# A change to a kernel

A Trainium2 kernel in raw Bass. Each change is traced through the code before it is run; then its result is given, and at the end why.

## The inputs

From the reference program:

~~~python
D_MODEL = 2048
BATCH = 1
SEQ = 256
DEPTH = 1
CHUNK = 64
EPS = 1e-6
ATTN_HEADS = 16
ATTN_KV_HEADS = 2
ATTN_HEAD_DIM = 64
ATTN_GROUP = ATTN_HEADS // ATTN_KV_HEADS
ATTN_WIDTH = ATTN_HEADS * ATTN_HEAD_DIM
ATTN_KV_WIDTH = ATTN_KV_HEADS * ATTN_HEAD_DIM
WINDOW = 128
WINDOW_CHUNKS = WINDOW // CHUNK
HG_WIDTH = D_MODEL - ATTN_WIDTH
HG_EXPAND = 128
HG_HEADS = HG_WIDTH // HG_EXPAND
HG_KEY_DIM = HG_EXPAND
HG_VAL_DIM = HG_WIDTH // HG_HEADS
HG_KEY_WIDTH = HG_HEADS * HG_KEY_DIM
D_MIX = ATTN_WIDTH + HG_WIDTH
D_FF = 5632
CONV_WIDTH = 3
SPLIT_SIZES = (ATTN_WIDTH, ATTN_KV_WIDTH, ATTN_KV_WIDTH, HG_KEY_WIDTH, HG_KEY_WIDTH, HG_WIDTH, HG_WIDTH)
SPLIT_POINTS = tuple(int(s) for s in np.cumsum(SPLIT_SIZES)[:-1])
D_IN_PROJ = int(sum(SPLIT_SIZES))
kernel_name = "hybrid_swa_hgrn2_convffn"
_drawn_inputs = setup_inputs
def setup_inputs(seed: int = 0) -> dict:
    key = jax.random.key(seed)
    ks = jax.random.split(key, 16)
    nrm = jax.random.normal
    return {
        "x": nrm(ks[0], (BATCH, SEQ, D_MODEL), jnp.float32),
        "attn_norm": 1.0 + 0.02 * nrm(ks[1], (DEPTH, D_MODEL), jnp.float32),
        "w_in": nrm(ks[2], (DEPTH, D_MODEL, D_IN_PROJ), jnp.float32) * D_MODEL ** -0.5,
        "q_norm": 1.0 + 0.02 * nrm(ks[3], (DEPTH, ATTN_HEAD_DIM), jnp.float32),
        "k_norm": 1.0 + 0.02 * nrm(ks[4], (DEPTH, ATTN_HEAD_DIM), jnp.float32),
        "attn_sinks": 0.5 * nrm(ks[5], (DEPTH, ATTN_HEADS), jnp.float32),
        "hg_lb_logits": 0.5 * nrm(ks[6], (DEPTH + 1, HG_KEY_WIDTH), jnp.float32),
        "hg_norm": 1.0 + 0.02 * nrm(ks[7], (DEPTH, HG_VAL_DIM), jnp.float32),
        "w_out": nrm(ks[8], (DEPTH, D_MIX, D_MODEL), jnp.float32) * D_MIX ** -0.5,
        "ffn_norm": 1.0 + 0.02 * nrm(ks[9], (DEPTH, D_MODEL), jnp.float32),
        "w_ffn_up": nrm(ks[10], (DEPTH, D_MODEL, 2 * D_FF), jnp.float32) * D_MODEL ** -0.5,
        "ffn_conv_w": nrm(ks[11], (DEPTH, CONV_WIDTH, 2 * D_FF), jnp.float32) * CONV_WIDTH ** -0.5,
        "ffn_conv_b": 0.01 * nrm(ks[12], (DEPTH, 2 * D_FF), jnp.float32),
        "w_ffn_down": nrm(ks[13], (DEPTH, D_FF, D_MODEL), jnp.float32) * D_FF ** -0.5,
    }
def setup_inputs(seed=0):
    import zlib
    import numpy as np
    out = dict(_drawn_inputs(seed))
    spreads = {}
    factors = {'attn_norm': 3.967,
     'q_norm': 8.0,
     'k_norm': 8.0,
     'attn_sinks': 8.0,
     'hg_norm': 6.236,
     'ffn_norm': 11.593,
     'ffn_conv_b': 24.499}
    for name, (base, spread) in spreads.items():
        noise = np.random.default_rng([zlib.crc32(name.encode()), seed]).standard_normal(out[name].shape)
        drawn = base * np.exp(spread * noise) if base else spread * noise
        out[name] = __import__('jax').numpy.asarray(drawn.astype(out[name].dtype))
    for name, factor in factors.items():
        out[name] = (out[name] * factor).astype(out[name].dtype)
    return out
~~~

## The kernel

This version passes the check below. Parts that the changes do not touch are left out, as marked.

~~~python
import concourse.bass as bass
from concourse import mybir
from contextlib import ExitStack
F32 = mybir.dt.float32
F32R = mybir.dt.float32r
I32 = mybir.dt.int32
ACT = mybir.ActivationFunctionType
ALU = mybir.AluOpType
AX = mybir.AxisListType.X
P = 128
D_MODEL, SEQ, CHUNK = 2048, 256, 64
EPS = 1e-6
HEADS, KV_HEADS, HEAD_DIM = 16, 2, 64
HG_HEADS, HG_DIM = 8, 128
D_FF, CONV = 5632, 3
KT = D_MODEL // P
KT_FF = D_FF // P
TT = SEQ // P
# ... lines 19 to 23 left out
GT = 512
# ... lines 25 to 28 left out
COL_HF = COL_HQ + HG_HEADS * HG_DIM
COL_HI = COL_HF + HG_HEADS * HG_DIM
COL_HG = COL_HI + HG_HEADS * HG_DIM
# ... lines 32 to 38 left out
OUT_GROUPS = D_MODEL // GT
COLUMN_TILES = [slice(0, HALF), slice(HALF, P)]
NARROW_TILES = [slice(k, k + NARROW) for k in range(0, P, NARROW)]
CHUNKS = KT // 4
Q_F0 = 1 + Q_GROUPS
QUADS_OUT = KT // 8
Q_OUT = Q_F0 + 4 * PAIRS
Q_UP = Q_OUT + QUADS_OUT * OUT_GROUPS
Q_DOWN = Q_UP + 2 * UP_GROUPS
DOWN_UNITS = KT_FF // 2
G_OUT = 0
G_UP = G_OUT + OUT_GROUPS
G_DOWN = G_UP + 2 * UP_GROUPS
# ... lines 52 to 57 left out
def hybrid_layer(nc, x, attn_norm, w_in, q_norm, k_norm, sinks, lb_logits, hg_norm, w_out,
                 ffn_norm, w_up, conv_w, conv_b, w_down, out):
    ctx = ExitStack()
    with ctx:
        def sb(name, shape, dt=F32):
            return ctx.enter_context(nc.sbuf_tensor(name, shape, dt))
        def sem(name):
            return ctx.enter_context(nc.semaphore(name))
# ... lines 66 to 75 left out
        ident = sb("ident", [P, P])
        head_mean = sb("head_mean", [P, P])
        all_mean = sb("all_mean", [P, P])
# ... lines 79 to 91 left out
        ss = sb("ss", [P, TT])
        ss_part = sb("ss_part", [P, TT, OUT_GROUPS])
        x_rms_row = sb("x_rms_row", [P, SEQ])
# ... lines 95 to 108 left out
        def sb_at(place, name, shape, dt=F32):
            size = 4
            for n in shape[1:]:
                size *= n
            start = place[0]
            place[0] += size
            place[0] += -place[0] % ROW
            assert place[0] <= place[1], name
            return nc.alloc_sbuf_tensor_at(name, shape, dt, offset=start)
        small = region("small_region", 8448)
        place = list(small)
        level_mask = sb_at(place, "level_mask", [P, NL - 1, TT, HALF])
        block_mask = sb_at(place, "block_mask", [P, TT, P])
        tile_start = sb_at(place, "tile_start", [P, 2 * SEQ])
        dist = sb_at(place, "dist", [P, KEYS])
        place = list(small)
        U = sb_at(place, "U", [P, 2, SEQ + 2])
        C = sb_at(place, "C", [P, 2, 2, SEQ])
        large = region("large_region", KT_FF * 2 * SEQ * 4)
        place = list(large)
        mix = sb_at(place, "mix", [P, KT, 2 * SEQ], F32R)
        FE = sb_at(place, "FE", [P, 2, SEQ])
        setup_place = list(place)
        QE = sb_at(place, "QE", [P, 2, SEQ])
        GE = sb_at(place, "GE", [P, TT, GC])
        OG = sb_at(place, "OG", [P, TT, 2, P])
        V = sb_at(place, "V", [P, TT, 2 * P])
        SG = sb_at(place, "SG", [P, 2 * SEQ])
        SQ = sb_at(place, "SQ", [P, 2 * SEQ])
        RS = sb_at(place, "RS", [P, 2 * SEQ])
        ST = sb_at(place, "ST", [P, 2, 3, P])
        shared = list(place)
        K = sb_at(place, "K", [P, 2, SEQ])
        LF = sb_at(place, "LF", [P, 2 * SEQ])
        B = sb_at(place, "B", [P, 2 * SEQ])
        XK = sb_at(place, "XK", [P, NL, 2 * SEQ])
        QB = sb_at(place, "QB", [P, 2 * SEQ])
        KB = sb_at(place, "KB", [P, 2 * SEQ])
        twice_centre = sb_at(place, "twice_centre", [P, 2 * SEQ // BLOCK])
        ahead_of_e = list(place)
        E = sb_at(place, "E", [P, NL + 1, 2, 2 * SEQ // 2])
        penalty = sb_at(ahead_of_e, "penalty", [P, PENALTIES, KEYS])
        place = list(setup_place)
        apart = sb_at(place, "apart", [P, KEYS])
        place = [large[0] + KT // 2 * 2 * SEQ * 4, large[0] + KT * 2 * SEQ * 4]
        kz = sb_at(place, "kz", [P, KV_HEADS * 2, SEQ])
        vt = sb_at(place, "vt", [P, 3, P])
        QN = sb_at(place, "QN", [P, 2, SEQ])
        PR = sb_at(place, "PR", [P, 4, KEYS])
        top = sb_at(place, "top", [P, 4, TT])
        place = list(setup_place)
        PT = sb_at(place, "PT", [P, 2, 2, 2, 2, P])
        exp_sink = sb("exp_sink", [P, 2, TT, 4])
# ... lines 162 to 168 stand in the diff
        loaded = [sem(f"loaded{i}") for i in range(RING)]
        units_hi = sem("units_hi")
        units_split = sem("units_split")
        units_used = sem("units_used")
        groups_evacuated = sem("groups_evacuated")
        x_loaded = [sem(f"x_loaded{t}") for t in range(TT)]
        second_gains_loaded = sem("second_gains_loaded")
        gains_loaded, small_loaded, conv_loaded = sem("gains_loaded"), sem("small_loaded"), sem("conv_loaded")
        ident_made, banks_cleared, mean_cleared, all_mean_made = (
            sem("ident_made"), sem("banks_cleared"), sem("mean_cleared"), sem("all_mean_made"))
        pool_done, masks_made, cols_made, params_made = (
            sem("pool_done"), sem("masks_made"), sem("cols_made"), sem("params_made"))
        setup_step, mask_step, dist_made = sem("setup_step"), sem("mask_step"), sem("dist_made")
        param_step, param_exp = sem("param_step"), sem("param_exp")
        rows_transposed, xk_cleared = sem("rows_transposed"), sem("xk_cleared")
# ... lines 184 to 191 stand in the diff
        att_squared, att_mean, att_ln, att_rs, k_normed = (
            sem("att_squared"), sem("att_mean"), sem("att_ln"), sem("att_rs"), sem("k_normed"))
        kz_made, v_transposed, vt_made = (
            sem("kz_made"), sem("v_transposed"), sem("vt_made"))
        scores_made, biased, max_made, top_made = (
            sem("scores_made"), sem("biased"), sem("max_made"), sem("top_made"))
        exp_made, p_transposed, pt_made, pv_made = (
            sem("exp_made"), sem("p_transposed"), sem("pt_made"), sem("pv_made"))
        sink_made, den_summed, den_inverted, p_scaled = (
            sem("sink_made"), sem("den_summed"), sem("den_inverted"), sem("p_scaled"))
        att_hi, att_lo = sem("att_hi"), sem("att_lo")
        sg_clamped, sg_exp, sg_ln, sg_made = (
            sem("sg_clamped"), sem("sg_exp"), sem("sg_ln"), sem("sg_made"))
        forget_scaled, forget_made, log_made, k_made, sum_made = (
            sem("forget_scaled"), sem("forget_made"), sem("log_made"), sem("k_made"), sem("sum_made"))
        exponents_made, decays_made, silu_q, q_scaled, silu_g = (
            sem("exponents_made"), sem("decays_made"), sem("silu_q"), sem("q_scaled"), sem("silu_g"))
        centre_made = sem("centre_made")
        halves_copied, halves_added = sem("halves_copied"), sem("halves_added")
        v_made, levels_made, st_written, st_turn, st_made, negated = (
            sem("v_made"), sem("levels_made"), sem("st_written"), sem("st_turn"), sem("st_made"),
            sem("negated"))
        o_made, o_squared, o_ln, o_rs = sem("o_made"), sem("o_squared"), sem("o_ln"), sem("o_rs")
        o_gated, o_turned, hg_hi, hg_lo = sem("o_gated"), sem("o_turned"), sem("hg_hi"), sem("hg_lo")
        u_cleared, tap2, tap1, tap0 = sem("u_cleared"), sem("tap2"), sem("tap1"), sem("tap0")
        silu_a, ab_made, gated_hi, gated_lo = (
            sem("silu_a"), sem("ab_made"), sem("gated_hi"), sem("gated_lo"))
        first_tile_done = sem("first_tile_done")
        last_added = sem("last_added")
        stored = sem("stored")
        w_in_v = w_in.rearrange("(k p) n -> p k n", p=P)
        w_ig_v = w_in[:, COL_HI:COL_HG + HG_HEADS * HG_DIM].rearrange("(k p) (a n) -> p k a n", p=P, a=2)
# ... lines 224 to 228 left out
        def pair_of(group):
            b = 2 * ((group + 1) % BANK_PAIRS)
            return bank[b], bank[b + 1]
        bank_x = [bank[4], bank[5], bank[6], bank[7], bank[1], bank[2], bank[3], bank[4]]
        X_BANKS = 7
        bank_rows = bank[5]
        bank_s, bank_p = bank[2:4], bank[4:6]
        low_banks, high_banks = [bank[0], bank[6]], [bank[1], bank[7]]
        banks_att = [high_banks if quad % 2 else low_banks for quad in range(Q_F0 + 1)]
        banks_o_att = [banks_att[3][0], banks_att[4][0], bank_s[0], bank_s[1]]
        bank_k_mean = bank[6]
# ... lines 240 to 244 left out
        bank_scores = [bank[2:4], bank[4:6]]
        bank_o = bank[4]
# ... lines 247 to 260 left out
        def _(sp):
# ... lines 262 to 284 left out
            sp.dma_start(sink[:, :], sinks.broadcast_to([P, HEADS])).then_inc(conv_loaded, 16)
# ... lines 286 to 301 left out
            with sp.Fori(0, OUT_GROUPS) as n:
# ... lines 303 to 305 left out
            with sp.Fori(0, UP_GROUPS) as g:
                load_channels(g * 2 + Q_UP, w_up_v, g * GC)
                load_channels(g * 2 + Q_UP + 1, w_up_v, g * GC + D_FF)
            with sp.Fori(0, OUT_GROUPS // 2) as m:
# ... lines 310 to 314 left out
        def _(pool):
# ... lines 316 to 320 left out
            pool.memset(ident[:, :], 0.0).then_inc(setup_step, 1)
            pool.wait_ge(setup_step, 1)
            pool.affine_select(out=ident[:, :], in_=ident[:, :], compare_op=ALU.not_equal, fill=1.0,
# ... lines 324 to 347 left out
            pool.memset(ST[:, :, :, :], 0.0).then_inc(masks_made, 1)
            def make_penalty(n):
                pool.tensor_scalar(penalty[:, n % PENALTIES, :], dist[:, :], 2.0 ** (-8.0 * (n + 1) / HEADS), None,
                                   ALU.mult).then_inc(penalties_made, 1)
            pool.wait_ge(dist_made, 4)
            for n in range(PENALTIES):
                make_penalty(n)
            pool.wait_ge(x_squared, 2 * TT)
            pool.memset(XK[:, :, :], 0.0).then_inc(xk_cleared, 1)
            for n in range(PENALTIES, HEADS):
                pool.wait_ge(biased, n - PENALTIES + 1)
                make_penalty(n)
        @block.scalar
        def _(act):
            act.dma_start(rows[0:KT, 0, :], attn_norm.rearrange("a (r c) -> (a r) c", c=P))\
                .then_inc(gains_loaded, 16)
            act.dma_start(rows[KT:2 * KT, 0, :], ffn_norm.rearrange("a (r c) -> (a r) c", c=P))\
                .then_inc(second_gains_loaded, 16)
            act.preload_act_table_set("natural_log_exp_and_others")
            def make_hi(quad, i):
                act.wait_ge(loaded[i], loads_until(quad) * 16)
                act.wait_ge(units_used, quad * RING + i + 1)
                act.copy(w_hi[:, i, :], raw[:, i, :]).then_inc(units_hi, 1)
            def inverse_rms(t, n):
                act.activation(ss[:, t:t + 1], ss[:, t:t + 1], ACT.Ln, scale=1.0 / D_MODEL,
# ... lines 373 to 382 stand in the diff
                    col = X_GAIN[1] + 4 * k + i
                    last = act.activation(hs[:, 4 * k + i, t * P:(t + 1) * P], out_b[:, i * P:(i + 1) * P],
                                          ACT.Identity, scale=cols[:, col:col + 1])
                last.then_inc(h_hi, 1)
            def first_hi(n):
                act.wait_ge(x_transposed, n + 1)
                for i in range(2):
                    tile = 2 * n + i
                    last = act.activation(hs[:, tile, 0:SEQ], bank_x[n][:, i * SEQ:(i + 1) * SEQ],
                                          ACT.Identity, scale=cols[:, X_GAIN[0] + tile:X_GAIN[0] + tile + 1])
                last.then_inc(h_hi, 1)
            def first_squares(t, half):
                c = slice(half * (D_MODEL // 2), (half + 1) * (D_MODEL // 2))
                act.activation(squares[:, t, c], xt[:, t, c], ACT.Square,
                               accum_out=ss_part[:, t, half:half + 1]).then_inc(x_squared, 1)
            act.wait_ge(cols_made, 1)
            first_hi(0)
            act.wait_ge(loaded[0], loads_until(0) * 16)
            act.copy(w_hi[:, 0, 0:HALF_UNIT], raw[:, 0, 0:HALF_UNIT]).then_inc(half_hi, 1)
            act.copy(w_hi[:, 0, HALF_UNIT:], raw[:, 0, HALF_UNIT:]).then_inc(units_hi, 1)
            first_hi(1)
            for k in range(1, CHUNKS):
                first_hi(2 * k)
                make_hi(0, k)
                first_hi(2 * k + 1)
            make_hi(1, 0)
            first_squares(0, 0)
            first_squares(0, 1)
            make_hi(1, 1)
            first_squares(1, 0)
            first_squares(1, 1)
            make_hi(1, 2)
            act.wait_ge(pool_done, 1)
# ... lines 416 to 430 stand in the diff
                act.activation(RS[:, 0:SEQ], bank_k_mean[:, 0:SEQ], ACT.Ln, bias=eps[:, :]).then_inc(att_ln, 1)
                act.wait_ge(att_ln, 1)
                act.activation(RS[:, 0:SEQ], RS[:, 0:SEQ], ACT.Exp, scale=-0.5).then_inc(att_rs, 1)
            def scale_of_queries(g):
                if g:
                    act.wait_ge(biased, g * 4)
                act.wait_ge(att_mean, g + 2)
                for t in range(TT):
                    last = act.activation(q_scale[:, :, t, :], head_means[g][:, :, t, :], ACT.Ln, bias=q_eps[:, t:t + 1])
                last.then_inc(att_ln, 1)
                act.wait_ge(att_ln, g + 2)
                act.activation(q_scale[:, :, :, :], q_scale[:, :, :, :], ACT.Exp, scale=-0.5).then_inc(att_rs, 1)
            act.wait_ge(w_in_taken, 1)
            act.activation(SQ[:, 0:SEQ], FE[:, 0, :], ACT.Square).then_inc(att_squared, 1)
            make_hi(2, 0)
            k_rms()
            act.wait_ge(v_transposed, 1)
            act.copy(vt[:, :, :].rearrange("p t c -> p (t c)"), bank_p[0][:, 0:3 * P]).then_inc(vt_made, 1)
            for i in range(1, RING):
                make_hi(2, i)
            def copy_halves(quad, n, banks):
                act.wait_ge(units_used, (quad + 2) * RING)
                if n == 0:
                    act.wait_ge(k_normed, 1)
# ... lines 455 to 458 left out
                for b in range(2):
                    act.copy(RS[:, b * SEQ:(b + 1) * SEQ], banks[b][:, SEQ:2 * SEQ]).then_inc(halves_copied, 1)
# ... lines 461 to 471 left out
            def copy_pt(g):
                if g >= 2:
                    act.wait_ge(pv_made, g - 1)
                for half in range(2):
                    act.wait_ge(p_transposed, g * 4 + half + 3)
                    act.copy(PT[:, g % 2, :, half, :, :].rearrange("p k a q -> p a k q"),
                             bank_p[half][:, :].rearrange("p (a k q) -> p a k q", a=2, k=2)).then_inc(pt_made, 1)
            def att_mix_hi(g):
                act.wait_ge(pv_made, g + 1)
                act.copy(mix[:, 2 * g:2 * g + 2, 0:SEQ], banks_o_att[g][:, :].rearrange("p (a t) -> p a t", a=2))\
# ... lines 482 to 503 left out
            def sigmoid_exp(taken, src):
                act.wait_ge(w_in_taken, taken)
                act.activation(SG[:, :], src, ACT.Exp, scale=-1.0).then_inc(sg_exp, 1)
            def hg_mix_hi(j):
                act.wait_ge(o_turned, j + 1)
                act.activation(mix[:, 2 * j + KT // 2:2 * j + 2 + KT // 2, 0:SEQ],
                               bank_o[:, :].rearrange("p (a t) -> p a t", a=2),
                               ACT.Identity, scale=cols[:, HG_GAIN:HG_GAIN + 1]).then_inc(hg_hi, 1)
            def sigmoid_rest(n):
# ... lines 513 to 515 left out
                act.activation(SG[:, :], SG[:, :], ACT.Exp, scale=-1.0).then_inc(sg_made, 1)
            def q_slot(j, quad, attention_ends=False):
# ... lines 518 to 523 left out
                for h in range(2):
                    act.activation(FE[:, h, :], SG[:, h * SEQ:(h + 1) * SEQ], ACT.Identity,
                                   scale=one_lb[:, bass.ds(j * 2 + h, 1)],
# ... lines 527 to 543 left out
            def i_slot(j, quad):
# ... lines 545 to 551 left out
                act.activation(KB[:, :], QB[:, :], ACT.Exp, scale=-0.5)
                act.activation(QB[:, :], QB[:, :], ACT.Exp, scale=0.5).then_inc(decays_made, 1)
# ... lines 554 to 559 left out
            def f_slot_of_next(j, quad, last=False):
                act.wait_ge(units_used, (quad + 1) * RING)
                for t in range(TT):
                    done = act.activation(V[:, t, :], bank_ig[j][t][:, OF_I], ACT.Identity, scale=ss[:, t:t + 1])
# ... lines 564 to 566 left out
                for t in range(TT):
                    done = act.activation(SG[:, t * GC:(t + 1) * GC], bank_ig[j][t][:, OF_G], ACT.Exp,
                                          scale=neg_ss[:, t:t + 1])
# ... lines 570 to 573 left out
                act.wait_ge(o_made, j + 1)
                for n in range(TT * 2):
                    done = act.activation(SQ[:, n * P:(n + 1) * P], bank_o[:, n * P:(n + 1) * P], ACT.Square,
                                          accum_out=o_ss[:, n:n + 1])
                done.then_inc(o_squared, 1)
                act.wait_ge(o_squared, j + 1)
                act.activation(o_ss[:, :], o_ss[:, :], ACT.Ln, scale=1.0 / HG_DIM, bias=eps[:, :])\
                    .then_inc(o_ln, 1)
                act.wait_ge(o_ln, j + 1)
                act.activation(o_ss[:, :], o_ss[:, :], ACT.Exp, scale=-0.5).then_inc(o_rs, 1)
                make_hi(quad + 1, 2)
                if not last:
                    copy_halves(quad, Q_GROUPS + 2 * j + 2, banks_f[j + 1])
                make_hi(quad + 1, 3)
            q_slot(0, Q_F0 + 1, attention_ends=True)
            for j in range(PAIRS - 1):
                i_slot(j, j * 4 + Q_F0 + 2)
                g_slot(j, j * 4 + Q_F0 + 3)
                f_slot_of_next(j, j * 4 + Q_F0 + 4)
                q_slot(j + 1, j * 4 + Q_F0 + 5)
            i_slot(PAIRS - 1, Q_OUT - 2)
            g_slot(PAIRS - 1, Q_OUT - 1)
            f_slot_of_next(PAIRS - 1, Q_OUT, last=True)
            hg_mix_hi(PAIRS - 1)
            def second_norm(n):
# ... lines 599 to 608 stand in the diff
                make_hi(Q_OUT + 2 * n + 1, 0)
                second_norm(n - 1)
                for i in range(1, RING):
                    make_hi(Q_OUT + 2 * n + 1, i)
                for i in range(RING):
                    make_hi(Q_OUT + 2 * n + 2, i)
            make_hi(Q_UP + 1, 0)
            second_norm(OUT_GROUPS - 1)
            make_hi(Q_UP + 1, 1)
# ... lines 618 to 624 stand in the diff
            make_hi(Q_UP + 1, 3)
            def last_tap(n, ab, g):
                act.wait_ge(groups_evacuated, n + BANK_PAIRS + G_UP + 1)
                for c in range(2):
                    col = g * 2 + ab * (N_CONV // 2) + c
                    act.activation(C[:, ab, c, :], U[:, c, 2:SEQ + 2], ACT.Identity,
                                   scale=cols[:, bass.ds(col + conv_col(2), 1)],
                                   bias=cols[:, bass.ds(col + C_BIAS, 1)]).then_inc(tap2, 1)
            def a_work(g, quad):
                make_hi(quad, 0)
                act.wait_ge(ab_made, g + FREE)
                last_tap(g * 2, 0, g)
                make_hi(quad, 1)
                act.wait_ge(tap0, g * 4 + 2)
                a = C[:, 0, :, :].rearrange("p c t -> p (c t)")
                act.activation(a, a, ACT.Silu).then_inc(silu_a, 1)
                for i in range(2, RING):
                    make_hi(quad, i)
            def b_work(g, quad):
                make_hi(quad, 0)
                last_tap(g * 2 + 1, 1, g)
                make_hi(quad, 1)
                make_hi(quad, 2)
                act.wait_ge(ab_made, g + 1 + FREE)
                act.copy(gated[:, bass.ds(g * 2, 2), 0:SEQ], C[:, 1, :, :]).then_inc(gated_hi, 1)
                make_hi(quad, 3)
            with act.Fori(0, UP_GROUPS - 1) as g:
                a_work(g, g * 2 + Q_UP + 2)
                b_work(g, g * 2 + Q_UP + 3)
# ... lines 654 to 659 left out
            for n in range(OUT_GROUPS):
# ... lines 661 to 665 left out
            c = slice((OUT_GROUPS - 1) * GT, OUT_GROUPS * GT)
# ... lines 667 to 669 left out
            act.wait_ge(stored, 16 * (OUT_GROUPS - 1 + TT))
        @block.vector
        def _(dve):
# ... lines 673 to 676 left out
            def evacuate(group, n, units, dst):
                dve.wait_ge(units_used, units + RING)
                b0, b1 = pair_of(group)
# ... lines 680 to 683 left out
                dve.tensor_tensor(dst, dst, x_rms_row[:, :].rearrange("p (c t) -> p c t", c=1)
                                  .broadcast_to([P, 2, SEQ]), ALU.mult).then_inc(groups_evacuated, 1)
# ... lines 686 to 705 left out
            def take(quad, src, dst):
                dve.wait_ge(units_used, (quad + 2) * RING)
                dve.tensor_tensor(dst, src[:, :].rearrange("p (a t) -> p a t", a=2),
                                  x_rms_row[:, :].rearrange("p (a t) -> p a t", a=1).broadcast_to([P, 2, SEQ]),
                                  ALU.mult).then_inc(w_in_taken, 1)
            def take_halves(n, banks, dst):
                add_halves(n, banks, dst).then_inc(halves_added, 1)
                dve.wait_ge(halves_added, n - Q_GROUPS + 1)
                dve.tensor_tensor(dst, dst,
                                  x_rms_row[:, :].rearrange("p (a t) -> p a t", a=1).broadcast_to([P, 2, SEQ]),
                                  ALU.mult).then_inc(w_in_taken, 1)
            def add_halves(n, banks, dst):
                for b in range(2):
                    dve.wait_ge(halves_copied, 2 * n + b + 1)
                    last = dve.tensor_tensor(dst[:, b, :], banks[b][:, 0:SEQ], RS[:, b * SEQ:(b + 1) * SEQ], ALU.add)
                return last
            dve.memset(all_mean[:, :], 1.0 / HG_DIM).then_inc(all_mean_made, 1)
            for b in (2, 3):
                last = dve.memset(bank[b][:, KEYS:], 0.0)
# ... lines 725 to 731 left out
            dve.tensor_copy(cols[:, 0:KT], bank[0][:, 0:KT]).then_inc(cols_made, 1)
# ... lines 733 to 741 left out
            for k in range(1, CHUNKS):
# ... lines 743 to 749 left out
            dve.tensor_scalar(later, far[first], float(CHUNK), None, ALU.add).then_inc(dist_made, 1)
# ... lines 751 to 762 left out
            dve.wait_ge(x_squared, 2 * TT)
            dve.tensor_reduce(ss[:, :], ss_part[:, :, 0:2], AX, ALU.add).then_inc(q_eps_from, 1)
            dve.wait_ge(q_eps_from, 1)
            dve.tensor_scalar(q_eps[:, :], ss[:, :], EPS / D_MODEL, EPS * EPS, ALU.mult, ALU.add).then_inc(x_summed, 1)
# ... lines 767 to 785 left out
            dve.wait_ge(row_made, 1)
            take(0, bank[0], FE[:, :, :])
# ... lines 788 to 801 left out
            def bias_and_max(g, pair):
# ... lines 803 to 824 left out
                dve.scalar_tensor_tensor(tops, tops, -1.0,
                                         neg_sink[:, first:first + 2].rearrange("p (h t) -> p h t", t=1)
                                         .broadcast_to([P, 2, TT]), ALU.mult, ALU.min).then_inc(top_made, 1)
            def scale_p(g, pair):
# ... lines 829 to 836 left out
                for h in (2 * pair, 2 * pair + 1):
                    p = PR[:, h, :].rearrange("p (t k) -> p t k", t=TT)
                    dve.tensor_tensor(p, p, den[:, g % 2, :, h:h + 1].broadcast_to([P, TT, P]), ALU.mult)\
# ... lines 840 to 873 left out
            def left_exponents(l):
                w = (LEVELS + [P])[l]
                b_left, _ = halves(B[:, :], w)
                r = b_left[:, :, w - 1:w].broadcast_to([P, SEQ // w, w])
                return dve.tensor_tensor(E[:, l, 0, :].rearrange("p (n w) -> p n w", w=w), r, b_left,
                                         ALU.subtract)
            def right_exponents(l):
                w = LEVELS[l]
                b_left, b_right = halves(B[:, :], w)
                r = b_left[:, :, w - 1:w].broadcast_to([P, SEQ // w, w])
# ... lines 884 to 896 left out
            def q_slot(j, quad, attention_ends=False):
# ... lines 898 to 933 left out
                dve.scalar_tensor_tensor(QB[:, :].rearrange("p (n w) -> p n w", w=BLOCK), in_blocks, 2.0,
                                         centre.broadcast_to([P, 2 * SEQ // BLOCK, BLOCK]),
# ... lines 936 to 959 left out
            def gather_scores(j, h):
# ... lines 961 to 963 left out
                banks = bank_scores[h]
                b, at = level_columns(NL - 1)
                for t in range(TT):
                    last = dve.tensor_copy(ST[0:HALF, h, t, HALF:P],
                                           banks[b][COLUMN_TILES[t], at + t * HALF:at + (t + 1) * HALF])
                last.then_inc(st_written, 1)
                dve.tensor_copy(ST[:, h, TT, :], banks[1][:, CROSS])
                for l, w in enumerate(MASKED_LEVELS):
# ... lines 972 to 975 left out
                    dve.copy_predicated(
# ... lines 977 to 979 left out
                        banks[b][:, at:at + P].rearrange("p (n w) -> p n w", w=w)).then_inc(st_written, 1)
                dve.wait_ge(st_written, (n + 1) * NL)
                dve.sem_inc(st_turn, 1)
                dve.copy_predicated(st, block_mask[:, :, :].rearrange("p t c -> p (t c)").bitcast(I32),
                                    banks[1][:, WITHIN:WITHIN + TT * P]).then_inc(st_made, 1)
# ... lines 985 to 991 left out
            def f_slot_of_next(j, quad, last=False):
# ... lines 993 to 995 left out
                for t in range(TT):
                    last_of = dve.scalar_tensor_tensor(GE[:, t, :], bank_ig[j][t][:, OF_G], ss[:, t:t + 1],
# ... lines 998 to 1023 left out
            def add_to_x(group, units, n):
                dve.wait_ge(units_used, units + RING)
                c = bass.ds(n * GT, GT)
                for t in range(TT):
                    last = dve.tensor_tensor(xt[:, t, c], xt[:, t, c], pair_of(group)[t][:, :], ALU.add)
                last.then_inc(groups_evacuated, 1)
            def second_norm(n):
                for t in range(TT):
                    second_lo_round(n, t, (CHUNKS + n) * TT + t, bank[4 + t])
            for i in range(RING):
                make_lo(Q_OUT + 2, i)
            for n in range(1, OUT_GROUPS):
                add_to_x(G_OUT + n - 1, (Q_OUT + n * QUADS_OUT) * RING, n - 1)
                make_lo(Q_OUT + 2 * n + 1, 0)
                second_norm(n - 1)
# ... lines 1039 to 1042 left out
            add_to_x(G_UP - 1, Q_UP * RING, OUT_GROUPS - 1)
            dve.memset(U[:, :, 0:2], 0.0).then_inc(u_cleared, 1)
            make_lo(Q_UP + 1, 0)
            second_norm(OUT_GROUPS - 1)
            dve.wait_ge(x_squared, 2 * TT + TT * OUT_GROUPS)
            dve.tensor_reduce(ss[:, :], ss_part[:, :, :], AX, ALU.add).then_inc(x_summed, 1)
            for i in range(1, RING):
                make_lo(Q_UP + 1, i)
            dve.wait_ge(row_made, 2)
            def taps(n, ab, g, quad):
                dst = U[:, :, 2:SEQ + 2]
                evacuate(G_UP + ab, n, (n + Q_UP + 1) * RING, dst)
# ... lines 1055 to 1080 left out
            with dve.Fori(0, UP_GROUPS - 1) as g:
                a_work(g, g * 2 + Q_UP + 2)
                b_work(g, g * 2 + Q_UP + 3)
            a_work(UP_GROUPS - 1, Q_DOWN)
            b_work(UP_GROUPS - 1, Q_DOWN + 1)
            for n in range(OUT_GROUPS):
# ... lines 1087 to 1091 left out
            c = slice((OUT_GROUPS - 1) * GT, OUT_GROUPS * GT)
            for t in range(TT):
                if t == 0:
                    dve.wait_ge(first_tile_done, OUT_GROUPS)
                else:
                    dve.wait_ge(units_used, Q_DOWN * RING + OUT_GROUPS * DOWN_UNITS + RING)
                dve.tensor_tensor(xt[:, t, c], xt[:, t, c], pair_of(G_DOWN + OUT_GROUPS - 1)[t][:, :], ALU.add)\
                    .then_inc(last_added, 1)
        @block.tensor
        def _(pe):
            def transpose(dst, src, n=P):
                return pe.transpose(dst, src, ident[0:n, 0:n])
            def keep_busy(times):
                for _ in range(times):
                    pe.matmul(bank[7][:, 0:P], all_mean[:, :], all_mean[:, :], start=True, stop=True)
            def turn_x(n, t):
                for i in range(2):
                    last = transpose(bank_x[n][:, i * SEQ + t * P:i * SEQ + (t + 1) * P],
                                     xt[:, t, (2 * n + i) * P:(2 * n + i + 1) * P])
                if t == TT - 1:
                    last.then_inc(x_transposed, 1)
            def second_norm(n):
                pe.wait_ge(groups_evacuated, G_OUT + n + 1 + BANK_PAIRS)
                if n:
                    pe.wait_ge(h_lo, (CHUNKS + n) * TT)
                for t in range(TT):
                    for i in range(4):
# ... lines 1119 to 1125 stand in the diff
                        for b in range(2):
                            c = slice(k * GC + b * P, k * GC + (b + 1) * P)
                            m = pe.matmul(banks[b][:, :], w_hi[:, i, c], hs[:, 4 * i + k, :],
                                          start=(first and k == 0), stop=(final and k == 3))
                    return m
                def low(first, final):
                    for k in range(4):
                        for b in range(2):
                            c = slice(k * GC + b * P, k * GC + (b + 1) * P)
                            m = pe.matmul(banks[b][:, 0:SEQ], w_lo[:, i, c], hs[:, 4 * i + k, 0:SEQ],
                                          start=(first and k == 0), stop=(final and k == 3))
                    return m
                if i % 2 == 0:
                    high(i == 0, False)
# ... lines 1140 to 1145 stand in the diff
                x_hi, x_lo = hs[:, tile, 0:SEQ], hs[:, tile, SEQ:2 * SEQ]
                for b in range(2):
                    c = slice(k * GC + b * P, k * GC + (b + 1) * P)
                    o = dst[:, b * SEQ:(b + 1) * SEQ]
                    pe.matmul(o, w_hi[:, i, c], x_hi, start=(tile == 0 and b == 0), stop=False,
                              skip_group_check=True)
                    pe.matmul(o, w_hi[:, i, c], x_lo, start=False, stop=False, skip_group_check=True)
                    last = pe.matmul(o, w_lo[:, i, c], x_hi, start=False, stop=(tile == KT - 1),
                                     skip_group_check=True)
                return last
            def unit_w_in(quad, i, dst):
                pe.wait_ge(units_split, quad * RING + i + 1 + RING)
                for k in range(4):
                    last = k_tile_w_in(i, 4 * i + k, k, dst)
                last.then_inc(units_used, 1)
            def unit_tokens(quad, i, group, src, k0, k_all, signal_first_tile=False):
                pe.wait_ge(units_split, quad * RING + i + 1 + RING)
                banks = pair_of(group)
                for t in range(TT):
                    for k in range(2):
                        hi, lo = w_hi[:, i, k * GT:(k + 1) * GT], w_lo[:, i, k * GT:(k + 1) * GT]
                        x_hi = src[:, k0 + k, t * P:(t + 1) * P]
                        x_lo = src[:, k0 + k, SEQ + t * P:SEQ + (t + 1) * P]
                        pe.matmul(banks[t][:, :], x_hi, hi, start=(k0 + k == 0), stop=False)
                        pe.matmul(banks[t][:, :], x_hi, lo, start=False, stop=False)
                        last = pe.matmul(banks[t][:, :], x_lo, hi, start=False, stop=(k0 + k == k_all - 1))
# ... lines 1172 to 1179 left out
            transpose(bank[0][:, 0:KT], rows[0:KT, 0, :], KT).then_inc(rows_transposed, 1)
# ... lines 1181 to 1187 left out
            def first_unit(i):
                for k in range(4):
                    if k == 0:
                        pe.wait_ge(h_lo, 2 * i + 1)
                        if i == 0:
                            pe.wait_ge(half_split, 1)
                        else:
                            pe.wait_ge(units_split, i + 1 + RING)
                    if k == 2:
                        pe.wait_ge(h_lo, 2 * i + 2)
                        if i == 0:
                            pe.wait_ge(units_split, 1 + RING)
                    last = k_tile_w_in(i, 4 * i + k, k, bank[0])
                last.then_inc(units_used, 1)
            for n in range(X_BANKS, KT // 2):
                pe.wait_ge(h_lo, n - X_BANKS + 1)
                for t in range(TT):
                    turn_x(n, t)
            for i in range(RING):
                first_unit(i)
                if i == 2:
                    pe.wait_ge(second_gains_loaded, 16)
                    pe.wait_ge(small_loaded, 16 * (1 + 4 + 1))
                    pe.wait_ge(conv_loaded, 16 * (1 + CONV + 1))
                    pe.wait_ge(cols_made, 1)
                    transpose(bank_rows[:, 0:N_SMALL], rows[0:N_SMALL, 0, :], N_SMALL)
                    for c in range(1 + CONV):
                        at = N_SMALL + c * N_CONV
# ... lines 1216 to 1224 stand in the diff
            unit_channels(1, 2, banks_att[1])
            pe.wait_ge(att_squared, 1)
            pe.matmul(bank_k_mean[:, 0:SEQ], head_mean[:, :], SQ[:, 0:SEQ], start=True, stop=True)\
                .then_inc(att_mean, 1)
            transpose(bank_p[0][:, 0:P], FE[:, 1, 0:P])
            transpose(bank_p[0][:, P:2 * P], FE[:, 1, CHUNK:P + CHUNK])
            transpose(bank_p[0][:, 2 * P:3 * P], FE[:, 1, P:SEQ]).then_inc(v_transposed, 1)
            unit_channels(1, 3, banks_att[1])
            def scores(g):
                kv = g // (Q_GROUPS // KV_HEADS)
                pe.wait_ge(w_in_taken, g + 2)
                pe.wait_ge(kz_made, 4)
                if g:
                    pe.wait_ge(biased, g * 4)
                rows_of = [slice(half * HEAD_DIM, (half + 1) * HEAD_DIM) for half in range(2)]
                for pair in range(2):
                    for t in range(TT):
                        at = pair * KEYS + t * P
                        for half in range(2):
                            r = rows_of[half]
                            for c in range(2):
                                queries = slice(t * P + c * CHUNK, t * P + (c + 1) * CHUNK)
                                first_key = (CHUNK + c * CHUNK) if t else 0
                                last = pe.matmul(bank_s[half][c * CHUNK:(c + 1) * CHUNK, at:at + P],
# ... lines 1249 to 1288 left out
            def attention(g, quad):
# ... lines 1290 to 1294 left out
                unit_channels(quad, 0, dst)
                unit_channels(quad, 1, dst)
# ... lines 1297 to 1304 left out
                unit_channels(quad, 2, dst)
                unit_channels(quad, 3, dst)
# ... lines 1307 to 1320 left out
            def q_slot(j, quad):
                pe.wait_ge(silu_g, j)
                for i in range(RING):
                    unit_channels(quad, i, banks_q[j])
# ... lines 1325 to 1389 left out
            def f_slot_of_next(j, quad):
                pe.wait_ge(w_in_taken, Q_F0 + 2 * j + 2)
                for i in range(RING):
                    unit_channels(quad, i, banks_f[j + 1])
# ... lines 1394 to 1398 left out
            unit_channels(Q_F0 + 1, 0, banks_q[0])
            unit_channels(Q_F0 + 1, 1, banks_q[0])
            turn_p(Q_GROUPS - 1)
            times_v(Q_GROUPS - 2)
            unit_channels(Q_F0 + 1, 2, banks_q[0])
            times_v(Q_GROUPS - 1)
            unit_channels(Q_F0 + 1, 3, banks_q[0])
            for j in range(PAIRS - 1):
                i_slot(j, j * 4 + Q_F0 + 2)
                g_slot(j, j * 4 + Q_F0 + 3)
                f_slot_of_next(j, j * 4 + Q_F0 + 4)
                q_slot(j + 1, j * 4 + Q_F0 + 5)
            i_slot(PAIRS - 1, Q_OUT - 2)
            g_slot(PAIRS - 1, Q_OUT - 1)
            pe.wait_ge(att_lo, Q_GROUPS)
            pe.wait_ge(st_made, 2 * PAIRS - 1 + FREE)
            for n in range(OUT_GROUPS):
                pe.wait_ge(groups_evacuated, G_OUT + n + 1)
                for u in range(KT // 2):
                    if n == 0 and 2 * u >= KT // 2:
                        pe.wait_ge(hg_lo, u - KT // 4 + 1)
                    unit_tokens(Q_OUT + n * QUADS_OUT + u // RING, u % RING, G_OUT + n, mix, 2 * u, KT)
                    if n == 0 and u == 1:
                        output(PAIRS - 1)
                    if n == 0 and u == 3:
# ... lines 1424 to 1435 stand in the diff
                if i == 0:
                    spread_rms(1)
            with pe.Fori(1, UP_GROUPS) as g:
                for ab in range(2):
                    pe.wait_ge(groups_evacuated, g * 2 + ab + G_UP + 1)
                    for i in range(RING):
                        unit_channels(g * 2 + ab + Q_UP, i, pair_of(G_UP + ab))
            with pe.Fori(0, OUT_GROUPS // 2) as m:
                for v in range(2 * DOWN_UNITS):
                    n, u = divmod(v, DOWN_UNITS)
                    if u == 0:
                        pe.wait_ge(groups_evacuated, m * 2 + n + G_DOWN + 1)
                    if v == DOWN_UNITS - 1:
                        pe.wait_ge(gated_lo, UP_GROUPS)
                    unit_tokens(m * (2 * DOWN_UNITS // RING) + Q_DOWN + v // RING, v % RING,
                                G_DOWN + n, gated, 2 * u, KT_FF, signal_first_tile=(u == DOWN_UNITS - 1))
_INS = ["x", "attn_norm", "w_in", "q_norm", "k_norm", "attn_sinks", "hg_lb_logits", "hg_norm", "w_out",
        "ffn_norm", "w_ffn_up", "ffn_conv_w", "ffn_conv_b", "w_ffn_down"]
_LAYER = {"w_in", "w_out", "w_ffn_up", "ffn_conv_w", "w_ffn_down"}
def kernel(**inputs):
    import numpy as _np
    import concourse.bacc as _bacc
    from concourse import mybir as _mybir
    from concourse.bass_utils import run_bass_kernel_spmd as _run
# ... lines 1460 to 1472 left out
~~~

## The check

Each version is built for the chip and then run in the instruction-level simulator with its race detector on. The run must end, and the outputs must be finite and agree with the reference within bounds. A version can fail by a data race, a semaphore race, a deadlock, NaN or inf, wrong values, a read of memory that it has not written, or a refusal by the build. The simulator fills memory that was never written with NaN and refuses most reads of bytes that still belong to an earlier tile.

## Change 1, to the kernel above

~~~diff
--- before.py
+++ after.py
@@ -162,7 +162,6 @@
         den = sb("den", [P, 2, TT, 4])
         place = list(shared)
         squares = sb_at(place, "squares", [P, TT, D_MODEL])
-        rms_diag = sb_at(place, "rms_diag", [P, TT, P])
         place = list(large)
         gated = sb_at(place, "gated", [P, KT_FF, 2 * SEQ], F32R)
         bank = [ctx.enter_context(nc.psum_tensor(f"bank{i}", [P, 512], F32)) for i in range(8)]
@@ -184,8 +183,8 @@
         w_in_taken = sem("w_in_taken")
         half_hi, half_split = sem("half_hi"), sem("half_split")
         penalties_made, q_eps_from = sem("penalties_made"), sem("q_eps_from")
-        x_squared, x_summed, x_rms, x_rs, x_diag, row_spread, row_made = (
-            sem("x_squared"), sem("x_summed"), sem("x_rms"), sem("x_rs"), sem("x_diag"),
+        x_squared, x_summed, x_rms, x_rs, row_spread, row_made = (
+            sem("x_squared"), sem("x_summed"), sem("x_rms"), sem("x_rs"),
             sem("row_spread"), sem("row_made"))
         x_transposed, h_hi, h_lo, u_summed = (
             sem("x_transposed"), sem("h_hi"), sem("h_lo"), sem("u_summed"))
@@ -373,10 +372,6 @@
                                bias=eps[:, :]).then_inc(x_rms, 1)
                 act.wait_ge(x_rms, n + 1)
                 act.activation(ss[:, t:t + 1], ss[:, t:t + 1], ACT.Exp, scale=-0.5).then_inc(x_rs, 1)
-            def rms_on_diagonal(t, n):
-                act.wait_ge(x_rs, n + 1)
-                act.activation(rms_diag[:, t, :], ident[:, :], ACT.Identity, scale=ss[:, t:t + 1])\
-                    .then_inc(x_diag, 1)
             def second_hi_round(k, t, n, out_b):
                 act.wait_ge(x_transposed, n + 1)
                 for i in range(4):
@@ -416,15 +411,14 @@
             act.wait_ge(x_summed, 1)
             for t in range(TT):
                 inverse_rms(t, t)
-                rms_on_diagonal(t, t)
+            act.wait_ge(x_rs, TT)
             act.activation(neg_ss[:, :], ss[:, :], ACT.Identity, scale=-1.0).then_inc(negated, 1)
             act.wait_ge(param_step, 2)
             act.activation(lb_t[:, 1:3, :], lb_t[:, 1:3, :], ACT.Exp).then_inc(param_exp, 1)
             make_hi(1, 3)
             def spread_row(n):
                 act.wait_ge(row_spread, n + 1)
-                act.activation(x_rms_row[:, :], bank[6][:, 0:SEQ], ACT.Identity, scale=float(HG_DIM))\
-                    .then_inc(row_made, 1)
+                act.copy(x_rms_row[:, :], bank[6][:, 0:SEQ]).then_inc(row_made, 1)
             spread_row(0)
             def k_rms():
                 act.wait_ge(att_mean, 1)
@@ -599,10 +593,10 @@
                 act.wait_ge(groups_evacuated, G_OUT + n + 1 + BANK_PAIRS)
                 c = slice(n * GT, (n + 1) * GT)
                 for t in range(TT):
+                    second_hi_round(n, t, (CHUNKS + n) * TT + t, bank[4 + t])
+                for t in range(TT):
                     act.activation(squares[:, t, c], xt[:, t, c], ACT.Square,
                                    accum_out=ss_part[:, t, n:n + 1]).then_inc(x_squared, 1)
-                for t in range(TT):
-                    second_hi_round(n, t, (CHUNKS + n) * TT + t, bank[4 + t])
             for i in range(RING):
                 make_hi(Q_OUT + 2, i)
             for n in range(1, OUT_GROUPS):
@@ -618,7 +612,6 @@
             act.wait_ge(x_summed, 2)
             for t in range(TT):
                 inverse_rms(t, TT + t)
-                rms_on_diagonal(t, TT + t)
             act.preload_act_table_set("silu_and_others")
             make_hi(Q_UP + 1, 2)
             spread_row(1)
@@ -1119,7 +1112,7 @@
                         last = transpose(bank[4 + t][:, i * P:(i + 1) * P],
                                          xt[:, t, (4 * n + i) * P:(4 * n + i + 1) * P])
                     last.then_inc(x_transposed, 1)
-            def unit_channels(quad, i, banks):
+            def unit_channels(quad, i, banks, in_the_middle=None):
                 pe.wait_ge(units_split, quad * RING + i + 1 + RING)
                 def high(first, final):
                     for k in range(4):
@@ -1140,6 +1133,8 @@
                     last = low(False, False)
                 else:
                     low(False, False)
+                    if in_the_middle is not None:
+                        in_the_middle()
                     last = high(False, i == RING - 1)
                 last.then_inc(units_used, 1)
             def k_tile_w_in(i, tile, k, dst):
@@ -1216,9 +1211,10 @@
                         last = transpose(bank_rows[:, at:at + N_CONV], rows[0:N_CONV, 1 + c, :], N_CONV)
                     last.then_inc(rows_transposed, 1)
             def spread_rms(n):
-                pe.wait_ge(x_diag, (n + 1) * TT)
-                pe.matmul(bank[6][:, 0:SEQ], all_mean[:, :], rms_diag[:, :, :].rearrange("p t c -> p (t c)"),
-                          start=True, stop=True).then_inc(row_spread, 1)
+                pe.wait_ge(x_rs, (n + 1) * TT)
+                for t in range(TT):
+                    last = transpose(bank[6][:, t * P:(t + 1) * P], ss[:, t:t + 1].broadcast_to([P, P]))
+                last.then_inc(row_spread, 1)
             unit_channels(1, 0, banks_att[1])
             unit_channels(1, 1, banks_att[1])
             spread_rms(0)
@@ -1424,12 +1420,12 @@
                         turn_output(PAIRS - 1)
                     if n and u == 1:
                         second_norm(n - 1)
+            def turn_last():
+                second_norm(OUT_GROUPS - 1)
             pe.wait_ge(groups_evacuated, G_UP + 1)
             for i in range(RING):
                 pe.wait_ge(h_lo, (CHUNKS + i + 1) * TT)
-                unit_channels(Q_UP, i, pair_of(G_UP))
-                if i == 1:
-                    second_norm(OUT_GROUPS - 1)
+                unit_channels(Q_UP, i, pair_of(G_UP), turn_last if i == 1 else None)
             pe.wait_ge(groups_evacuated, G_UP + 2)
             for i in range(RING):
                 unit_channels(Q_UP + 1, i, pair_of(G_UP + 1))
~~~

### Trace

1. Hunks in order.
- `rms_diag` is removed from the `shared` region, behind `squares`.
- Semaphore `x_diag` is removed.
- `rms_on_diagonal` is removed from the scalar queue, with both its calls. The first place gains `act.wait_ge(x_rs, TT)` before `neg_ss`.
- `spread_row` becomes a plain copy of `bank[6][:, 0:SEQ]`, without the factor `HG_DIM`.
- Scalar `second_norm` runs `second_hi_round` for both t before the squares.
- `unit_channels` gains `in_the_middle`, called in the odd-i branch between `low` and `high`.
- `spread_rms` waits on `x_rs` and makes two transposes of a broadcast `ss` column into bank 6.
- `second_norm(OUT_GROUPS - 1)` moves from after unit 1 of `Q_UP` into its middle.

2. Value of the new spread. Is the row the same number? Before, all_mean (1/128) times a diagonal, times 128, gave ss[n] on every output partition. Now `transpose(bank[6][:, t * P:(t + 1) * P], ss[:, t:t + 1].broadcast_to([P, P]))` has in[k, m] = ss[k, t], so in.T @ ident gives out[m, n] = sum over k of ss[k] * ident[k, n] = ss[n]. For t = 0 this fills columns 0..127, for t = 1 columns 128..255. The copy then needs no factor, and dropping `scale=float(HG_DIM)` matches.

3. Are the operands legal? `ss` is F32 [P, TT] in SBUF; the slice [P, 1] broadcast to [P, P] keeps the partition on dim 0 and gives step 0 on the free dim. `ident[0:n, 0:n]` with n = 128 is F32, and the output is an F32 bank slice of 512 bytes. The Trainium skill's PSUM page allows a transpose to write the input dtype, and its warning about paired half-words concerns 1- and 2-byte elements only. It states no ban on a zero free step for a TensorE operand. A small doubt stays with the builder on that operand.

4. Bits in bank 6. Does the second transpose's start spoil the first? It may clear the bank's written bits, yet not the data, and nothing accumulates onto columns 0..127 afterwards. The data stay put for the scalar copy.

5. Order of the `ss` read by TensorE. `inverse_rms(t, n)` ends in `.then_inc(x_rs, 1)` on the Exp that writes `ss[:, t:t+1]`. First use: t = 0, 1 bring x_rs to 2, and `pe.wait_ge(x_rs, (n + 1) * TT)` with n = 0 waits for 2. Second use: `inverse_rms(t, TT + t)` brings 3 and 4, and n = 1 waits for 4. Only ScalarE increments it, so no partial mix can meet the wait early. `row_spread` sits on the last transpose; matmuls complete in program order, so the first has landed as well.

6. Can `ss` be overwritten under that read? The next writer is the vector `tensor_reduce(ss...)` behind `x_squared >= 2 * TT + TT * OUT_GROUPS` = 12. ScalarE reaches those squares only after `spread_row(0)` waited for `row_spread` 1, which follows the read. No write of `ss` is printed after the second read. Closed by `act.wait_ge(row_spread, n + 1)`.

7. Does `neg_ss` see finished values? It reads both columns of `ss`, and the added `act.wait_ge(x_rs, TT)` waits for both Exps. This replaces the wait that the removed function carried. In the second norm, ScalarE reads `ss` no further after the Exps in the printed lines.

8. Bank 6 conflicts. The first spread lies between `unit_channels(1, 1, banks_att[1])` (banks 1 and 7) and the k mean. The k-mean matmul into bank 6 waits for `att_squared`, whose ScalarE instruction is queued after `spread_row(0)` and waits `w_in_taken`, itself behind `dve.wait_ge(row_made, 1)`. So the copy out of bank 6 is complete. Earlier, bank 6 held `bank_x[2]`; its reads are released through h_hi and h_lo, and `first_unit` waits on h_lo. In the FFN phase, `pair_of` with the two pairs that leave banks 4 and 5 to `second_norm` uses banks 0..3, so bank 6 is free of both.

9. Memory of the removed tile. `squares` starts at the same place, so its overlap with K, LF, B and XK is unchanged. Pool's XK memset waits `x_squared` 4, after all first squares. Removing `rms_diag` only takes away an alias. No printed line still names `rms_diag` or `x_diag`.

10. Squares after the hi rounds. Trip n = 0: ScalarE waits groups_evacuated 1 + BANK_PAIRS, then `x_transposed` 9 and 10 (indices 8, 9), writes hs for k = 0, then squares. Middle trip n = 2: indices 12, 13. Last n = 3: indices 14, 15. Could delaying x_squared starve anyone? The second-phase waiter is the vector wait for 12, placed after vector `second_norm(3)`. That one needs h_hi, now raised earlier, and the squares themselves have no wait. No cycle.

11. Does a later writer touch `xt` during the moved squares? `add_to_x` for n + 1 writes other columns. The down-projection adds to the same columns come after the vector engine's x_squared wait of 12. The `squares` bytes are later covered by `gated`, whose hi copies are on ScalarE behind these instructions and the chain of `x_summed` 2. The hs writes still follow `x_transposed`, which follows all earlier readers on the in-order TensorE.

12. The call in the middle, deadlock question. i = 1 is odd, so it reaches `in_the_middle()`. At that point unit 1 has not raised `units_used`. `second_norm(3)` on TensorE waits groups_evacuated 3 + 1 + BANK_PAIRS and h_lo (4 + 3) * 2 = 14. Evacuation of group 3 is `add_to_x(G_UP - 1, Q_UP * RING, ...)`, needing units_used Q_UP * 4 + 4; with the initial credit of RING that is every unit before `Q_UP`. h_lo 14 comes from vector `second_norm(2)`, queued before that add. Neither needs unit 1 of `Q_UP`.
Next, ScalarE does `make_hi(Q_UP + 1, 0)`, needing units_used (Q_UP + 1) * 4 + 1, so only unit 0, already raised. It then runs `second_norm(3)`, fed by the mid-unit transposes, and only afterwards `make_hi(Q_UP + 1, 1)`, needing unit 1. TensorE goes on to `high` without waiting for them, so unit 1 completes. Vector `make_lo(Q_UP + 1, 0)` likewise needs unit 0 only. Units 2 and 3 wait h_lo 14 and 16, both reachable.

13. Does the insertion break an open accumulation? `pair_of(G_UP)` with group 4 gives banks 2 and 3; the transposes go to 4 and 5. Their bit clearing is per bank, so the partial sums in 2 and 3 keep their bits. Reuse of banks 4 and 5 is guarded by `pe.wait_ge(h_lo, (CHUNKS + n) * TT)`. The weight slot w_hi[:, 1] is held until `units_used`, still on the last `high` matmul.

14. Table sets. `spread_row(1)` runs after the silu preload; copy and identity are fillers in every set by the Trainium skill's ScalarE page, so the new copy gives right values.

15. Weighing. No fault was found. The riskiest new access is TensorE's direct read of `ss` with a zero step, closed in order by `pe.wait_ge(x_rs, (n + 1) * TT)`; the rest of the doubt is the builder's view of that broadcast operand. The forecast is a pass.

Verdict before the run: it passes the check (chance of passing: 88 in 100).

### Result

The version passed the check. It also gave the right result on a Trainium2 chip.

## Why change 1 passed

A near version failed with a data race:

~~~text
RaceCondition: Single-core race (core 0)
READ(ss) without proper synchronization with prior op WRITE(ss) which is Activation instruction #34, but this READ is only synchronized with Activation instructions through #33.
Prior Instruction I-1069 : ACT Activation wait:S[x_rms]>=2 out=[dt.float32@ss_set+1:[[2, 128], [1, 1]]] in=[dt.float32@ss_set+1:[[2, 128], [1, 1]], 0, -0.5, 0] func=ActivationFunctionType.Exp  update:S[x_rs]++1
Current Instruction I-1070 : ACT Activation out=[dt.float32@neg_ss_set:[[2, 128], [1, 2]]] in=[dt.float32@ss_set:[[2, 128], [1, 2]], 0, -1, 0] func=ActivationFunctionType.Identity  update:S[negated]++1
~~~

From that version to this one:

~~~diff
--- before.py
+++ after.py
@@ -412,4 +412,5 @@
             for t in range(TT):
                 inverse_rms(t, t)
+            act.wait_ge(x_rs, TT)
             act.activation(neg_ss[:, :], ss[:, :], ACT.Identity, scale=-1.0).then_inc(negated, 1)
             act.wait_ge(param_step, 2)
~~~

The easiest place to break was `neg_ss`. It reads both columns of `ss` directly after the two `inverse_rms` calls, on the same ScalarE queue. Before the change, `rms_on_diagonal(t, t)` stood between and carried `act.wait_ge(x_rs, n + 1)`, which reached 2 at t = 1. With that function gone, the added `act.wait_ge(x_rs, TT)` is what orders the read.

The near version lacks only that line. Its message names the pair: I-1069, the Exp that writes `ss_set+1` and raises `x_rs`, and I-1070, the Identity that writes `neg_ss`. The read was ordered only through Activation #33, likely the second Ln, because I-1069 itself had waited `S[x_rms]>=2`. The Exp, #34, was uncovered.

The rule is that order on one queue does not make a read see the previous write; a wait on its completion semaphore, or an explicit drain, does. The message shows it. The Trainium skill's VectorE page reports stale reads without a semaphore, including a ScalarE accumulator output used as the next operation's `scale`. The near version on a chip: not run.

The new reader, TensorE, has its own `pe.wait_ge(x_rs, (n + 1) * TT)`, with counts 2 and 4.

The trace in hindsight. Step 7 decided it: the added wait covers both Exps and stands in for the removed function's wait. Step 15 ranked TensorE's read of `ss` as riskiest, while the near version failed at the `neg_ss` read that step 7 had closed. Steps 8, 12 and 13 rest on the unprinted values of `BANK_PAIRS` and `RING`; step 9's overlap list rests on the unprinted `NL`. Step 10 rests partly on the unprinted body of the vector engine's lo round. The pass settles the simulator and builder side of step 3's doubt about the broadcast operand, and the reported right result on a Trainium2 chip settles that operand there too.

To carry over. When a removed helper contained a semaphore wait, check each later reader on the same engine that relied on it: on ScalarE, a read of bytes that an earlier activation writes needs a wait that covers that activation, or an explicit drain.
